# A change to a kernel

A Trainium2 kernel in Tile. Each change is traced through the code before it is run; then its result is given, and at the end why.

## The inputs

From the reference program:

~~~python
D_MODEL = 1024
BATCH = 1
SEQ = 512
DEPTH = 1
HEAD_DIM = 64
SB_HEADS = 8
DIL_PAIRS = ((128, 1), (512, 4), (2048, 16))
DIL_HEADS_PER_GROUP = 4
DIL_HEADS = DIL_HEADS_PER_GROUP * len(DIL_PAIRS)
SB_WIDTH = SB_HEADS * HEAD_DIM
DIL_WIDTH = DIL_HEADS * HEAD_DIM
DIL_OUT_WIDTH = DIL_HEADS_PER_GROUP * HEAD_DIM
IN_WIDTH = 3 * SB_WIDTH + 3 * DIL_WIDTH + 2 * D_MODEL
D_FF = ((8 * D_MODEL + 3 * 256 - 1) // (3 * 256)) * 256
Q_BLOCK = 128
RMS_EPS = 1e-6
ALIBI_MAX_BIAS = 8.0
SPLITS = tuple(int(c) for c in np.cumsum([SB_WIDTH, SB_WIDTH, SB_WIDTH, DIL_WIDTH, DIL_WIDTH, DIL_WIDTH, D_MODEL]))
kernel_name = "hybrid_stickbreak_dilated_gated"
_drawn_inputs = setup_inputs
def setup_inputs(seed: int = 0) -> dict:
    key = jax.random.key(seed)
    ks = jax.random.split(key, 11)
    f32 = jnp.float32
    def nrm(k, shape, fan_in):
        return jax.random.normal(k, shape, f32) * (fan_in ** -0.5)
    return {
        "x": jax.random.normal(ks[0], (BATCH, SEQ, D_MODEL), f32),
        "norm_mix_g": 1.0 + 0.01 * jax.random.normal(ks[1], (DEPTH, D_MODEL), f32),
        "w_in": nrm(ks[2], (DEPTH, D_MODEL, IN_WIDTH), D_MODEL),
        "w_sb_up": nrm(ks[3], (DEPTH, SB_WIDTH, D_MODEL), SB_WIDTH),
        "w_dil_up": nrm(ks[4], (DEPTH, DIL_OUT_WIDTH, D_MODEL), DIL_OUT_WIDTH),
        "w_out": nrm(ks[5], (DEPTH, D_MODEL, D_MODEL), D_MODEL),
        "norm_ffn_g": 1.0 + 0.01 * jax.random.normal(ks[6], (DEPTH, D_MODEL), f32),
        "w_ffn_in": nrm(ks[7], (DEPTH, D_MODEL, 2 * D_FF), D_MODEL),
        "w_ffn_out": nrm(ks[8], (DEPTH, D_FF, D_MODEL), D_FF),
        "norm_final_g": 1.0 + 0.01 * jax.random.normal(ks[9], (D_MODEL,), f32),
    }
def setup_inputs(seed=0):
    import zlib
    import numpy as np
    out = dict(_drawn_inputs(seed))
    spreads = {}
    factors = {'norm_mix_g': 8.0, 'norm_ffn_g': 7.821, 'norm_final_g': 5.701}
    for name, (base, spread) in spreads.items():
        noise = np.random.default_rng([zlib.crc32(name.encode()), seed]).standard_normal(out[name].shape)
        drawn = base * np.exp(spread * noise) if base else spread * noise
        out[name] = __import__('jax').numpy.asarray(drawn.astype(out[name].dtype))
    for name, factor in factors.items():
        out[name] = (out[name] * factor).astype(out[name].dtype)
    return out
~~~

## The kernel

This version passes the check below.

~~~python
import math
from contextlib import ExitStack, nullcontext
import concourse.bass as bass
import concourse.bass_isa as bass_isa
import concourse.tile as tile
from concourse import mybir
from concourse._compat import with_exitstack
from concourse.masks import make_identity
F32 = mybir.dt.float32
F32R = mybir.dt.float32r
BF16 = mybir.dt.bfloat16
AF = mybir.ActivationFunctionType
ALU = mybir.AluOpType
P = 128
S = 512
D = 1024
KD = D // P
DFF = 2816
KF = DFF // P
EPS = 1e-6
NEG = -(2.0 ** 100)
NOSYNC = mybir.DependencyInfo(mybir.DependencyClass.NoSync, mybir.DependencyReason.SCHED_ONLY)
BANKS = {"proj": 2, "att": 3}
RAW, NQ, N4, N2, NS = 3, 16, 9, 6, 4
@with_exitstack
def trunk_kernel(ctx, tc, xT, gains, w_in, w_up, w_o, w_f, w_d, bias, out):
    nc = tc.nc
    V, A, G, T = nc.vector, nc.scalar, nc.gpsimd, nc.tensor
    cp = ctx.enter_context(tc.tile_pool(name="cp", bufs=1))
    wp = ctx.enter_context(tc.tile_pool(name="wp", bufs=3))
    xp = ctx.enter_context(tc.tile_pool(name="xp", bufs=1))
    pp = ctx.enter_context(tc.tile_pool(name="pp", bufs=2, space=bass.MemoryType.PSUM))
    def pair(name):
        return pp.tile([P, 2, S], F32, tag="att", name=name, bufs=BANKS["att"])
    def bank(tag, name):
        if tag == "proj":
            return pp.tile([P, S], F32, tag=tag, name=name, bufs=BANKS[tag])
        return pair(name)[:, 0, :]
    warm = cp.tile([P, P], BF16)
    V.memset(warm, 0.0)
    pw = bank("proj", "warm")
    for _ in range(9):
        T.matmul(pw, warm, warm.unsqueeze(1).to_broadcast([P, 4, P]), start=True, stop=True)
    A.preload_act_table_set("natural_log_exp_and_others")
    chunks = []
    def add_chunks(ap, n, per):
        for i in range(n):
            chunks.append((ap[i], per))
    add_chunks(w_in, 46, 1024)
    add_chunks(w_up, 8, 768)
    add_chunks(w_o, 8, 1024)
    add_chunks(w_f, 44, 1024)
    for f in range(KD):
        for o, n in ((0, 1024), (1024, 1024), (2048, 768)):
            chunks.append((w_d[f][:, o:o + n], n))
    raws, parts = {}, {}
    state = {"dma": 0, "split": 0}
    def dma_chunk(i):
        ap, n = chunks[i]
        r = wp.tile([P, 1024], F32, tag="raw", name=f"raw{i}", bufs=RAW)
        nc.sync.dma_start(out=r[:, :n], in_=ap)
        raws[i] = r
    def split_chunk(i):
        n = chunks[i][1]
        r = raws.pop(i)
        hi = wp.tile([P, 1024], F32R, tag="whi", name=f"whi{i}")
        lo = wp.tile([P, 1024], F32R, tag="wlo", name=f"wlo{i}")
        A.copy(hi[:, :n], r[:, :n])
        V.tensor_tensor(out=lo[:, :n], in0=r[:, :n], in1=hi[:, :n].bitcast(F32), op=ALU.subtract)
        parts[i] = (hi, lo)
    def weights(i, ahead=2):
        with tc.high_priority() if i > 4 else nullcontext():
            while state["split"] <= min(i + ahead, len(chunks) - 1):
                j = state["split"]
                while state["dma"] <= min(j + 2, len(chunks) - 1):
                    dma_chunk(state["dma"])
                    state["dma"] += 1
                split_chunk(j)
                state["split"] += 1
        return parts[i]
    def mm3(ps, shi, slo, mhi, mlo, first, last):
        T.matmul(ps, shi, mhi, start=first, stop=False)
        T.matmul(ps, shi, mlo, start=False, stop=False)
        T.matmul(ps, slo, mhi, start=False, stop=last)
    def split_to(hi, lo, src):
        A.copy(hi, src)
        V.tensor_tensor(out=lo, in0=src, in1=hi.bitcast(F32), op=ALU.subtract)
    xh, xl = [], []
    sqp = ctx.enter_context(tc.tile_pool(name="sqp", bufs=2))
    gt = cp.tile([P, 24], F32)
    nc.gpsimd.dma_start(out=gt, in_=gains)
    def norm_split(k, x, gcol, hi, lo):
        g = gt[:, gcol + k:gcol + k + 1]
        i = A.mul(hi, x, g)
        V.scalar_tensor_tensor(out=lo, in0=x, scalar=g, in1=hi.bitcast(F32), op0=ALU.mult, op1=ALU.subtract)
        return i
    def norm_square(k, x, acc, name):
        sq = acc if k == 0 else sqp.tile([P, S], F32, tag="sq", name=f"sq{name}_{k}")
        A.activation(sq, x, AF.Square)
        if k:
            G.tensor_tensor(out=acc, in0=acc, in1=sq, op=ALU.add)
    attp = tc.tile_pool(name="attp", bufs=1)
    ap_ = attp.__enter__()
    def wide(name, dt=F32):
        return ap_.tile([P, 2, S], dt, tag="t4", name=name, bufs=N4)
    def small(name, dt=F32):
        return ap_.tile([P, S], dt, tag="t2", name=name, bufs=N2)
    acc1 = cp.tile([P, S], F32, tag="acc", name="acc1")
    for i in range(2):
        raws[i] = wp.tile([P, 1024], F32, tag="raw", name=f"raw{i}", bufs=RAW)
        parts[i] = tuple(wp.tile([P, 1024], F32R, tag=f"w{t}", name=f"w{t}{i}") for t in ("hi", "lo"))
    state.update(dma=2, split=2)
    xw = []
    for k in range(KD):
        if k % 2 == 0:
            cs = slice(k * P, (k + 2) * P)
            for i in range(2):
                nc.sync.dma_start(out=raws[i][:, cs], in_=w_in[i][:, cs])
                if i == 0:
                    xw.append(wide(f"x{k // 2}"))
                    nc.sync.dma_start(out=xw[-1][:, 0, :], in_=xT[k])
        else:
            nc.sync.dma_start(out=xw[-1][:, 1, :], in_=xT[k])
    for k in range(KD):
        cs = slice(k * P, (k + 2) * P)
        if k % 2 == 0:
            split_to(parts[0][0][:, cs], parts[0][1][:, cs], raws[0][:, cs])
        hi = xp.tile([P, S], F32R, tag=f"xh{k}", name=f"xh{k}")
        lo = xp.tile([P, S], F32R, tag=f"xl{k}", name=f"xl{k}")
        last_split = norm_split(k, xw[k // 2][:, k % 2, :], 0, hi, lo)
        if k % 2 == 0:
            split_to(parts[1][0][:, cs], parts[1][1][:, cs], raws[1][:, cs])
        xh.append(hi)
        xl.append(lo)
    with tc.high_priority():
        for x in xw:
            i = A.activation(x, x, AF.Square)
            tc.add_manual_dep(i.ins, last_split.ins.name, NOSYNC, reason="issue order")
        V.tensor_tensor(out=xw[0], in0=xw[0], in1=xw[1], op=ALU.add)
        V.tensor_tensor(out=xw[2], in0=xw[2], in1=xw[3], op=ALU.add)
        V.tensor_tensor(out=xw[0], in0=xw[0], in1=xw[2], op=ALU.add)
        V.tensor_tensor(out=acc1, in0=xw[0][:, 0, :], in1=xw[0][:, 1, :], op=ALU.add)
    ident = cp.tile([P, P], F32)
    make_identity(nc, ident)
    idb = cp.tile([P, P], BF16)
    V.tensor_copy(idb, ident)
    ones = cp.tile([P, P], F32)
    G.memset(ones, 1.0)
    mh = cp.tile([P, 8], F32)
    G.memset(mh, -0.5)
    tri0 = small("tri0")[:, :P]
    G.memset(tri0, -1.0)
    G.affine_select(out=tri0, in_=tri0, pattern=[[-1, P]], compare_op=ALU.is_ge, fill=0.0, base=0, channel_multiplier=1)
    tri = cp.tile([P, P], F32R)
    V.tensor_copy(tri, tri0)
    mask0 = small("mask0")[:, :2 * P].rearrange("p (a b) -> p a b", a=2)
    G.memset(mask0, NEG)
    G.affine_select(out=mask0, in_=mask0, pattern=[[0, 2], [-1, P]], compare_op=ALU.is_ge, fill=0.0, base=0, channel_multiplier=1)
    mask = cp.tile([P, 2, P], BF16)
    V.tensor_copy(mask, mask0)
    def blk(t, kind, c):
        if kind == 0:
            return t[:, c * P:(c + 1) * P]
        return t.rearrange("p (i c) -> p c i", c=4)[:, c, :]
    def row_factors(acc, sq, n, name, ps=None):
        if ps is None:
            ps = bank("att", f"ss{name}")
        for t in (acc, sq):
            for j in range(n if t is not None else 0):
                T.matmul(ps[:, j:j + 1], blk(t, j // 4, j % 4), ones[:, 0:1], start=t is acc and j == 0,
                         stop=t is sq or sq is None, skip_group_check=True)
        ms = cp.tile([P, 8], F32, tag="ms", name=f"ms{name}")
        V.tensor_scalar(out=ms[:, :n], in0=ps[:, :n], scalar1=1.0 / D, scalar2=EPS, op0=ALU.mult, op1=ALU.add)
        r = cp.tile([P, 8], F32, tag="r", name=f"r{name}")
        G.tensor_tensor(out=r[:, :n], in0=ms[:, :n], in1=mh[:, :n], op=ALU.pow)
        return r
    def broadcast_rows(r, c0, n, name, ps=None):
        dg = sqp.tile([P, S], F32, tag="sq", name=f"dg{name}")
        for c in range(n):
            d = dg[:, c * P:(c + 1) * P]
            if c % 2:
                A.mul(d, ident, r[:, c:c + 1])
            else:
                V.tensor_scalar_mul(d, ident, r[:, c:c + 1])
        if ps is None:
            ps = bank("att", f"rb{name}")
        T.matmul(ps[:, :n * P], ones, dg[:, :n * P], start=True, stop=True)
        return ps
    ticks, steps = [0], []
    free = [0] * BANKS["att"]
    def can_take():
        return min(free) <= ticks[0]
    def take(name):
        assert can_take()
        free.remove(min(free))
        free.append(1 << 30)
        return pair(name)
    def give(after):
        free.remove(1 << 30)
        free.append(ticks[0] + after)
    def start(gen, after=0):
        steps.append([ticks[0] + after, gen])
    def tick(n=1):
        ticks[0] += n
        for s in list(steps):
            if (s[0]() if callable(s[0]) else ticks[0] >= s[0]):
                try:
                    w = next(s[1])
                    s[0] = w if callable(w) else ticks[0] + w
                except StopIteration:
                    steps.remove(s)
    rows = {}
    def row_steps():
        p = take("rows")
        with tc.high_priority():
            rows["r1"] = row_factors(acc1, None, 8, "1", p[:, 0, :])
        yield 7
        give(3)
        with tc.high_priority():
            rbp = broadcast_rows(rows["r1"], 0, 4, "1", p[:, 1, :])
            rows["rb"] = cp.tile([P, S], F32, tag="rb", name="rb1")
            V.tensor_copy(rows["rb"], rbp)
    ci = [0]
    def next_weights(ahead=2):
        w = weights(ci[0], ahead)
        ci[0] += 1
        return w
    def product(ps, mh_, ml_, w, nk, first=True, last=True, k0=0, between={}):
        hi, lo = w
        for k in range(nk):
            cs = slice(k * P, (k + 1) * P)
            mm3(ps, hi[:, cs], lo[:, cs], mh_[k0 + k], ml_[k0 + k], first and k == 0, last and k == nk - 1)
            tick()
            if k in between:
                with tc.high_priority():
                    between[k]()
    def proj_feature(name, scale=None, ps=None, blocks=False):
        if ps is None:
            ps = bank("proj", f"pj{name}")
            product(ps, xh, xl, next_weights(), KD)
        rb = rows["rb"]
        o = ap_.tile([P, S], F32, tag="qk", name=name, bufs=NQ)
        view = (lambda t, out=False: t.rearrange("p (c i) -> p i c" if out else "p (i c) -> p i c", c=4)) if blocks else (lambda t, out=False: t)
        with tc.high_priority():
            if scale is None:
                V.tensor_tensor(out=view(o, True), in0=view(ps), in1=view(rb), op=ALU.mult)
            else:
                V.scalar_tensor_tensor(out=view(o, True), in0=view(ps), scalar=scale, in1=view(rb), op0=ALU.mult, op1=ALU.mult)
        return o
    def proj_token(name, kind, wide_, pairs=0):
        v = ap_.tile([P, 4, wide_], F32, tag=name, name=name)
        nk = 1024 // wide_
        if wide_ == 512:
            banks = []
            for i in range(pairs):
                while not can_take():
                    tick()
                p = take(f"pv{name}{i}")
                banks += [p[:, 0, :], p[:, 1, :]]
            banks += [bank("proj", f"pv{name}{c}") for c in range(len(banks), 4)]
            order = [(j, c) for j in range(KD // nk) for c in range(4)]
            w = {}
        else:
            w = {0: next_weights(), 1: next_weights(1)}
            order = [(j, c) for c in range(4) for j in range(KD // nk)]
            banks = {}
        for j, c in order:
            if j not in w:
                w[j] = next_weights()
            if c not in banks if wide_ != 512 else False:
                banks[c] = bank("proj", f"pv{name}{c}")
            ps = banks[c][:, :wide_]
            whi, wlo = w[j]
            for i in range(nk):
                k = j * nk + i
                cs = slice(i * wide_, (i + 1) * wide_)
                mm3(ps, blk(xh[k], kind, c), blk(xl[k], kind, c), whi[:, cs], wlo[:, cs], k == 0, k == KD - 1)
                tick()
            if j == KD // nk - 1:
                with tc.high_priority():
                    A.mul(v[:, c, :], ps, rows["r1"][:, 4 * kind + c:4 * kind + c + 1])
        for i in range(pairs if wide_ == 512 else 0):
            give(4)
        return v
    o_hi, o_lo = {}, {}
    def split_out(i, name, src):
        if i < 4:
            hi = ap_.tile([P, S], F32R, tag=f"oh{name}", name=f"oh{name}")
            lo = ap_.tile([P, S], F32R, tag=f"ol{name}", name=f"ol{name}")
        else:
            hi, lo = (ap_.tile([P, S], F32R, tag="st", name=f"o{t}{name}", bufs=NS) for t in "hl")
        split_to(hi, lo, src)
        o_hi[i], o_lo[i] = hi, lo
    hs = [slice(0, 64), slice(64, 128)]
    def sb_pair(n, q, k, v, hb, done):
        def scores(name, parts):
            ps = take(f"z{n}{name}")
            for i, (a, o) in enumerate(parts):
                for h in range(2):
                    T.matmul(ps[:, h, o:o + S - a * P], k[hs[h], a * P:(a + 1) * P], q[hs[h], a * P:], start=i == 0, stop=False, skip_group_check=True)
            for h in range(2):
                diag = ps[:, h, :].rearrange("p (a b) -> p a b", b=P)
                diag = diag[:, 0:4:3, :] if len(parts) == 2 else diag[:, 0:1, :]
                T.matmul(diag, idb, mask[:, :len(parts)], start=False, stop=False, skip_group_check=True)
            return ps
        def breaks(name, ps, w):
            new = wide if w == S else lambda nm, dt=F32: small(nm, dt).rearrange("p (h q) -> p h q", h=2)
            ps = ps[:, :, :w]
            t, hi, lo = new(f"t{n}{name}"), new(f"h{n}{name}", F32R), new(f"l{n}{name}", F32R)
            A.activation(t, ps, AF.Abs)
            A.activation(t, t, AF.Exp, scale=-1.0)
            A.activation(t, t, AF.Ln, bias=1.0)
            V.scalar_tensor_tensor(out=t, in0=ps, scalar=0.0, in1=t, op0=ALU.max, op1=ALU.add)
            split_to(hi, lo, t)
            return ps, t, hi, lo, lambda: new(f"e{n}{name}")
        def weigh(ps, t, hi, lo, new):
            for m in (hi, lo):
                for h in range(2):
                    T.matmul(ps[:, h, :], tri, m[:, h, :], start=False, stop=m is lo, skip_group_check=True)
            e = new()
            A.activation(e, ps, AF.Exp)
            return e
        def side(o, lhs, rhs, first):
            for h in range(2):
                T.matmul(o[hs[h]], lhs(h), rhs[:, h, :], start=first, stop=False, skip_group_check=True)
        yield can_take
        bx = breaks("x", scores("x", [(1, 0), (3, 384)]), S)
        t0 = ticks[0]
        yield 2
        yield can_take
        by = breaks("y", scores("y", [(2, 0)]), 256)
        yield 2
        yield can_take
        bz = breaks("z", scores("z", [(0, 0)]), S)
        t1 = ticks[0]
        yield max(14 - (t1 - t0), 1)
        ex = weigh(*bx)
        give(4)
        yield max(t1 + 14 - ticks[0], 3)
        ey = weigh(*by)
        give(4)
        yield 4
        ez = weigh(*bz)
        give(4)
        val = lambda a: lambda h: v()[:, a, (hb + h) * 64:(hb + h + 1) * 64]
        one = lambda h: ones[:, :64]
        yield lambda: v() is not None
        yield can_take
        pb = take(f"b{n}")
        side(pb[:, 1, 0:384], one, bx[1][:, :, 0:384], True)
        side(pb[:, 1, 384:512], one, bx[1][:, :, 384:512], False)
        side(pb[:, 0, 256:512], one, by[1], True)
        f = wide(f"f{n}").rearrange("p a b -> p (a b)")[:, 256:1024]
        A.activation(f, pb.rearrange("p a b -> p (a b)")[:, 256:1024], AF.Exp, scale=-1.0)
        side(pb[:, 0, 0:256], val(2), ey, False)
        done.append(n)
        yield 3
        yield can_take
        pa = take(f"a{n}")
        side(pa[:, 1, 0:384], val(1), ex[:, :, 0:384], True)
        side(pa[:, 1, 384:512], val(3), ex[:, :, 384:512], False)
        side(pa[:, 0, :], val(0), ez, True)
        o = small(f"o{n}")
        A.copy(o[:, :P], pa[:, 0, :P])
        V.tensor_tensor(out=o[:, P:], in0=pa[:, 0, P:], in1=f[:, 256:640], op=ALU.mult)
        V.tensor_tensor(out=o[:, P:], in0=pa[:, 1, 0:384], in1=o[:, P:], op=ALU.add)
        V.tensor_tensor(out=o[:, 256:], in0=o[:, 256:], in1=f[:, 0:256], op=ALU.mult)
        V.tensor_tensor(out=o[:, 256:], in0=pb[:, 0, 0:256], in1=o[:, 256:], op=ALU.add)
        V.tensor_tensor(out=o[:, 384:], in0=o[:, 384:], in1=f[:, 640:768], op=ALU.mult)
        V.tensor_tensor(out=o[:, 384:], in0=pa[:, 1, 384:512], in1=o[:, 384:], op=ALU.add)
        give(6)
        give(6)
        split_out(n, f"s{n}", o)
    def by_token(t):
        return t.rearrange("p h (c i) -> p h i c", c=4)
    def by_block(t):
        return t.rearrange("p h (i c) -> p h i c", c=4)
    def dil_pair(n, q, k, v):
        cb = [slice(c * P, (c + 1) * P) for c in range(4)]
        tl = [None] * 4
        for g in (1, 2, 0, 3):
            yield can_take
            ps = take(f"d{n}{g}")
            gq, c0 = g % 3, g // 3
            for c in range(c0, 4):
                for h in range(2):
                    T.matmul(ps[:, h, cb[c]], k[gq][hs[h], cb[c - c0]], q[gq][hs[h], cb[c]], start=True, stop=True)
            tl[g] = wide(f"p{n}{g}")
            vt = lambda y: y[:, :, c0 * P:].rearrange("p h (c i) -> p h c i", i=P)
            V.tensor_tensor(out=vt(tl[g]), in0=vt(ps), in1=bt[:, 2 * n:2 * n + 2, g, :].unsqueeze(2).to_broadcast([P, 2, 4 - c0, P]), op=ALU.add)
            give(5)
            yield 4
        t0, t1, t2, t3 = tl
        m, mb = wide(f"m{n}"), wide(f"mb{n}")
        V.tensor_tensor(out=mb, in0=t1, in1=t2, op=ALU.max)
        V.tensor_tensor(out=by_block(m), in0=by_block(t0), in1=by_token(mb), op=ALU.max)
        V.tensor_tensor(out=m[:, :, P:], in0=m[:, :, P:], in1=t3[:, :, P:], op=ALU.max)
        flat = lambda y: y.rearrange("p h s -> p (h s)")
        G.partition_all_reduce(flat(mb), flat(m), P, bass_isa.ReduceOp.max)
        for g in (1, 2, 0, 3):
            t = tl[g]
            if g in (1, 2):
                V.tensor_tensor(out=by_token(t), in0=by_token(t), in1=by_block(mb), op=ALU.subtract)
                A.activation(t, t, AF.Exp)
            else:
                s = slice(P * (g // 3), S)
                V.tensor_tensor(out=t[:, :, s], in0=t[:, :, s], in1=mb[:, :, s], op=ALU.subtract)
                A.activation(t[:, :, s], t[:, :, s], AF.Exp)
        V.tensor_tensor(out=m, in0=t1, in1=t2, op=ALU.add)
        V.tensor_tensor(out=by_block(mb), in0=by_block(t0), in1=by_token(m), op=ALU.add)
        V.tensor_tensor(out=mb[:, :, P:], in0=mb[:, :, P:], in1=t3[:, :, P:], op=ALU.add)
        yield 36
        yield lambda: v() is not None
        yield can_take
        pn = take(f"n{n}")
        for g in (1, 2, 0, 3):
            o = pn[:, int(g in (1, 2)), :]
            for c in range(g // 3, 4):
                for h in range(2):
                    cl = (2 * n + h) * 64
                    T.matmul(o[hs[h], cb[c]], v()[g % 3][:, c - g // 3, cl:cl + 64], tl[g][hs_all, h, cb[c]],
                             start=g < 2 and c == 0, stop=g > 1 and c == 3, skip_group_check=True)
        yield can_take
        pl = take(f"dl{n}")[:, 0, :]
        for h in range(2):
            T.matmul(pl[hs[h]], ones[:, :64], mb[:, h, :], start=True, stop=True)
        rl, nb = small(f"rl{n}"), small(f"nb{n}")
        A.copy(nb, pn[:, 1, :])
        V.reciprocal(rl, pl)
        nt = small(f"nt{n}")
        one = lambda t: t.unsqueeze(1)
        V.tensor_tensor(out=by_block(one(nt)), in0=by_block(one(pn[:, 0, :])), in1=by_token(one(nb)), op=ALU.add)
        V.tensor_tensor(out=rl, in0=nt, in1=rl, op=ALU.mult)
        give(6)
        give(6)
        split_out(4 + n, f"d{n}", rl)
    hs_all = slice(0, P)
    vals = {}
    done = []
    bt = None
    def sb_all():
        for n in range(4):
            yield lambda: f"k{n}" in vals
            yield 4
            yield from sb_pair(n, vals[f"q{n}"], vals[f"k{n}"], lambda: vals.get("vs"), 2 * n, done)
    def dil_all():
        nonlocal bt
        yield lambda: len(done) == 4
        bt = ap_.tile([P, 4, 512], F32, tag="vs", name="bt").rearrange("p a (b c) -> p a b c", b=4)
        nc.gpsimd.dma_start(out=bt.rearrange("p a b c -> p (a b c)"), in_=bias)
        yield 12
        for n in range(2):
            yield lambda: f"dk{n}2" in vals
            yield 4
            yield from dil_pair(n, [vals[f"dq{n}{g}"] for g in range(3)], [vals[f"dk{n}{g}"] for g in range(3)], lambda: vals.get("vd"))
    def project(n):
        vals[f"q{n}"] = proj_feature(f"sq{n}", 0.125)
        vals[f"k{n}"] = proj_feature(f"sk{n}")
    def project_dil(n):
        for g in range(3):
            vals[f"dq{n}{g}"] = proj_feature(f"dq{g}{n}", 0.125, blocks=g > 0)
            vals[f"dk{n}{g}"] = proj_feature(f"dk{g}{n}", blocks=g > 0)
    pf = take("first")
    first = [pf[:, i, :] for i in range(2)]
    w = [next_weights(1 - i) for i in range(2)]
    for j in range(KD):
        for i in range(2):
            cs = slice(j * P, (j + 1) * P)
            mm3(first[i], w[i][0][:, cs], w[i][1][:, cs], xh[j], xl[j], j == 0, j == KD - 1)
    def first_steps():
        yield from row_steps()
        give(3)
        vals["q0"] = proj_feature("sq0", 0.125, first[0])
        vals["k0"] = proj_feature("sk0", None, first[1])
    start(first_steps(), 10)
    start(sb_all())
    start(dil_all())
    vals["vs"] = proj_token("vs", 0, 512, 1)
    project(1)
    project(2)
    project_dil(0)
    project(3)
    vd = [proj_token("vd0", 0, 256)]
    v12 = proj_token("vd12", 1, 512, 1)
    vals["vd"] = vd + [v12[:, :, 0:256], v12[:, :, 256:512]]
    project_dil(1)
    gs, gd = [], []
    for f in range(KD):
        gs.append(proj_feature(f"gs{f}"))
        gd.append(proj_feature(f"gd{f}"))
    while steps:
        tick()
    mhi, mlo = [], []
    for f in range(KD):
        whi, wlo = next_weights()
        pu = pair(f"up{f}")
        p1, p2 = pu[:, 0, :], pu[:, 1, :]
        product(p1, o_hi, o_lo, (whi, wlo), 4)
        product(p2, o_hi, o_lo, (whi[:, 512:], wlo[:, 512:]), 2, k0=4)
        A.activation(gs[f], gs[f], AF.Sigmoid)
        A.activation(gd[f], gd[f], AF.Sigmoid)
        V.tensor_tensor(out=gs[f], in0=p1, in1=gs[f], op=ALU.mult)
        V.tensor_tensor(out=gd[f], in0=p2, in1=gd[f], op=ALU.mult)
        V.tensor_tensor(out=gs[f], in0=gs[f], in1=gd[f], op=ALU.add)
        hi = xp.tile([P, S], F32R, tag=f"xh{f}", name=f"mh{f}")
        lo = xp.tile([P, S], F32R, tag=f"xl{f}", name=f"ml{f}")
        split_to(hi, lo, gs[f])
        mhi.append(hi)
        mlo.append(lo)
    attp.__exit__(None, None, None)
    fp = ctx.enter_context(tc.tile_pool(name="fp", bufs=1))
    x2, uh, ul = [], [], []
    acc2 = cp.tile([P, S], F32, tag="acc", name="acc2")
    xall = fp.tile([P, KD, S], F32)
    for f in range(KD):
        x = xall[:, f, :]
        nc.gpsimd.dma_start(out=x, in_=xT[f])
        ps = bank("proj", f"po{f}")
        product(ps, mhi, mlo, next_weights(), KD)
        V.tensor_tensor(out=x, in0=ps, in1=x, op=ALU.add)
        hi = fp.tile([P, S], F32R, tag=f"uh{f}", name=f"uh{f}")
        lo = fp.tile([P, S], F32R, tag=f"ul{f}", name=f"ul{f}")
        norm_split(f, x, 8, hi, lo)
        norm_square(f, x, acc2, "2")
        x2.append(x)
        uh.append(hi)
        ul.append(lo)
    def row_sums():
        rows["r2"] = row_factors(acc2, None, 4, "2")
    def row_spread():
        rows["rb2"] = cp.tile([P, S], F32, tag="rb", name="rb2")
        V.tensor_copy(rows["rb2"], broadcast_rows(rows["r2"], 0, 4, "2"))
    hh, hl = [], []
    for i in range(KF):
        pf = pair(f"pf{i}")
        with tc.manual_schedule(engines={mybir.EngineType.PE}) if i == 0 else nullcontext():
            product(pf[:, 0, :], uh, ul, next_weights(), KD)
            product(pf[:, 1, :], uh, ul, next_weights(), KD, between={} if i else {0: row_sums, 6: row_spread})
        rb2 = rows["rb2"]
        ab = fp.tile([P, 2, S], F32, tag="fab", name=f"fab{i}", bufs=2)
        V.tensor_tensor(out=ab, in0=pf, in1=rb2.unsqueeze(1).to_broadcast([P, 2, S]), op=ALU.mult)
        a = ab[:, 0, :]
        A.activation(a, a, AF.Silu)
        V.tensor_tensor(out=a, in0=a, in1=ab[:, 1, :], op=ALU.mult)
        if i < KD:
            hi = xp.tile([P, S], F32R, tag=f"xh{i}", name=f"hh{i}")
            lo = xp.tile([P, S], F32R, tag=f"xl{i}", name=f"hl{i}")
        else:
            hi = fp.tile([P, S], F32R, tag=f"hh{i}", name=f"hh{i}")
            lo = fp.tile([P, S], F32R, tag=f"hl{i}", name=f"hl{i}")
        split_to(hi, lo, a)
        hh.append(hi)
        hl.append(lo)
    acc3 = cp.tile([P, S], F32, tag="acc", name="acc3")
    def finish_block(f, ps, cs):
        x = x2[f][:, cs]
        V.tensor_tensor(out=x, in0=ps[:, cs], in1=x, op=ALU.add)
        if f < KD - 1:
            sq = acc3 if f == 0 else sqp.tile([P, S], F32, tag="sq", name=f"sq3_{f}")
            A.activation(sq, x, AF.Square)
            if f:
                G.tensor_tensor(out=acc3, in0=acc3, in1=sq, op=ALU.add)
        else:
            A.activation(lsq[:, cs], x, AF.Square)
        A.mul(x, x, gt[:, 16 + f:17 + f])
    for f in range(KD - 1):
        ps = bank("proj", f"pd{f}")
        for j, nk in ((0, 8), (8, 8), (16, 6)):
            product(ps, hh, hl, next_weights(), nk, j == 0, j == 16, k0=j)
        finish_block(f, ps, slice(0, S))
    ws = [next_weights(2 - j) for j in range(3)]
    lsq = sqp.tile([P, S], F32, tag="sq", name="lsq")
    hs = S // 2
    def scale_rows(half, rb3, parts):
        cs = slice(half * hs, (half + 1) * hs)
        if half:
            rs3 = sqp.tile([P, S], F32, tag="sq", name="rs3")[:, :hs]
            A.copy(rs3, rb3)
        for eng, f, n in parts:
            y = xall[:, f:f + n, cs]
            if eng is G:
                for j in range(n):
                    G.tensor_tensor(out=y[:, j], in0=y[:, j], in1=rs3, op=ALU.mult)
                continue
            V.tensor_tensor(out=y, in0=y, in1=rb3.unsqueeze(1).to_broadcast([P, n, hs]), op=ALU.mult)
        for i, (_, f, n) in enumerate(parts):
            (nc.scalar if half and i % 2 else nc.sync).dma_start(out=out[half, :, f:f + n, :], in_=xall[:, f:f + n, cs])
    def half_sums(half):
        cs = slice(half * hs, (half + 1) * hs)
        rows[half] = row_factors(acc3[:, cs], lsq[:, cs], 2, f"3{half}")
    def half_spread(half):
        return broadcast_rows(rows[half], 0, 2, f"3{half}")[:, :hs]
    def first_half():
        scale_rows(0, half_spread(0), [(V, 0, 2), (V, 2, 2), (V, 4, 2), (V, 6, 2)])
    order = tc.manual_schedule(engines={mybir.EngineType.PE})
    order.__enter__()
    for half in range(2):
        cs = slice(half * hs, (half + 1) * hs)
        ps = bank("proj", f"pd7{half}")
        for w, j, nk in zip(ws, (0, 8, 16), (8, 8, 6)):
            product(ps[:, cs], [t[:, cs] for t in hh], [t[:, cs] for t in hl], w, nk, j == 0, j == 16, k0=j,
                    between={0: {5: lambda: half_sums(0)}, 8: {6: first_half}}.get(j, {}) if half else {})
        finish_block(KD - 1, ps, cs)
    pw = bank("proj", "warm2")
    for _ in range(4):
        T.matmul(pw, warm, warm.unsqueeze(1).to_broadcast([P, 4, P]), start=True, stop=True)
    half_sums(1)
    scale_rows(1, half_spread(1), [(V, 0, 1), (V, 1, 2), (V, 3, 2), (G, 6, 2), (V, 5, 1)])
    order.__exit__(None, None, None)
def _layout(inputs, np):
    def feature(w, cols):
        k = w.shape[0] // P
        return w[:, cols].reshape(k, P, P).transpose(1, 0, 2).reshape(P, k * P)
    def token(w, wide):
        n = D * wide // (P * 1024)
        return list(w.reshape(n, D // (P * n), P, wide).transpose(0, 2, 1, 3).reshape(n, P, 1024))
    def fb(c0, i):
        return slice(c0 + i * P, c0 + (i + 1) * P)
    w = inputs["w_in"][0]
    ch = []
    def sb(n):
        return [feature(w, fb(0, n)), feature(w, fb(512, n))]
    def dil(n):
        return [feature(w, fb(c, 2 * g + n)) for g in range(3) for c in (1536, 2304)]
    ch += sb(0) + token(w[:, 1024:1536], 512) + sb(1) + sb(2) + dil(0) + sb(3)
    ch += token(w[:, 3072:3328], 256) + token(w[:, 3328:3840], 512) + dil(1)
    for f in range(KD):
        ch.append(feature(w, fb(3840, f)))
        ch.append(feature(w, fb(4864, f)))
    wf, wd = inputs["w_ffn_in"][0], inputs["w_ffn_out"][0]
    fch = []
    for i in range(KF):
        fch.append(feature(wf, fb(0, i)))
        fch.append(feature(wf, fb(DFF, i)))
    up = [np.concatenate([feature(inputs["w_sb_up"][0], fb(0, f)), feature(inputs["w_dil_up"][0], fb(0, f))], axis=1) for f in range(KD)]
    gains = [inputs[n].reshape(KD, P).transpose(1, 0) for n in ("norm_mix_g", "norm_ffn_g", "norm_final_g")]
    return {
        "in_xT_dram": inputs["x"][0].transpose(1, 0).reshape(KD, P, S),
        "in_gains_dram": np.concatenate(gains, axis=1),
        "in_w_in_dram": np.stack(ch),
        "in_w_up_dram": np.stack(up),
        "in_w_out_dram": np.stack([feature(inputs["w_out"][0], fb(0, f)) for f in range(KD)]),
        "in_w_ffn_in_dram": np.stack(fch),
        "in_w_ffn_out_dram": np.stack([feature(wd, fb(0, f)) for f in range(KD)]),
    }
def _alibi(np):
    slopes = np.exp2(-8.0 * np.arange(1, 13, dtype=np.float32) / np.float32(12)).astype(np.float32)
    kk, qq = np.arange(P)[:, None], np.arange(P)[None, :]
    t = np.zeros((P, 4, 4, P), np.float32)
    for h in range(4):
        same = (kk % 4) == (qq % 4)
        cases = [
            (slopes[h], qq - kk, qq >= kk, 1),
            (slopes[4 + h], qq - kk, qq >= kk, 4),
            (slopes[8 + h], qq // 4 - kk // 4, same & (qq >= kk), 16),
            (slopes[h], P + qq - kk, kk >= qq, 1),
        ]
        for g, (sl, dist, ok, dil) in enumerate(cases):
            t[:, h, g, :] = np.where(ok, -(sl * (dist * dil).astype(np.float32)), np.float32(-1e30))
    return t.reshape(P, 16 * P)
def kernel(**inputs):
    import numpy as np
    import concourse.bacc as bacc
    from concourse.bass_utils import run_bass_kernel_spmd
    inputs = {n: np.asarray(a) for n, a in inputs.items()}
    arrays = {n: np.ascontiguousarray(a) for n, a in _layout(inputs, np).items()}
    arrays["in_bias_dram"] = _alibi(np)
    nc = bacc.Bacc("TRN2", target_bir_lowering=False, num_devices=1)
    args = [nc.dram_tensor(n, a.shape, mybir.dt.from_np(a.dtype), kind="ExternalInput").ap() for n, a in arrays.items()]
    args.append(nc.dram_tensor("out_0_dram", (2, P, KD, S // 2), F32, kind="ExternalOutput").ap())
    with tile.TileContext(nc, schedule_with_timeline_sim=True) as tc:
        trunk_kernel(tc, *args)
    r = run_bass_kernel_spmd(nc, [arrays], core_ids=[0])
    got = r.results[0]["out_0_dram"]
    return np.ascontiguousarray(got.transpose(0, 3, 2, 1)).reshape(1, S, D)
~~~

## The check

Each version is built for the chip and then run in the instruction-level simulator with its race detector on. The run must end, and the outputs must be finite and agree with the reference within bounds. A version can fail by a data race, a semaphore race, a deadlock, NaN or inf, wrong values, a read of memory that it has not written, or a refusal by the build. The simulator fills memory that was never written with NaN and refuses most reads of bytes that still belong to an earlier tile. Tile gives a tile its slot at its first write; tiles of one tag take their slots in the order in which the code first writes them, while other ready work may be reordered; a deadlock over slots is found when the kernel is built.

## Change 1, to the kernel above

~~~diff
--- before.py
+++ after.py
@@ -22,6 +22,17 @@
 NOSYNC = mybir.DependencyInfo(mybir.DependencyClass.NoSync, mybir.DependencyReason.SCHED_ONLY)
 BANKS = {"proj": 2, "att": 3}
 RAW, NQ, N4, N2, NS = 3, 16, 9, 6, 4
+HALVES = [0, 4, 1, 5, 2, 6, 3, 7]
+PARTS = [range(0, 6), range(6, 12), range(12, 18), range(18, 22)]
+FFN = []
+for _i in range(KF):
+    FFN.append(("in", _i))
+    if _i >= 6:
+        _p, _j = divmod(_i - 6, 6)
+        _n = [1, 1, 1, 1, 2, 2][_j] if _p < 2 else 2
+        _done = sum(1 for _s in FFN if _s[0] == "out" and _s[1] == _p)
+        FFN += [("out", _p, _f) for _f in range(_done, _done + _n)]
+FFN += [("out", 3, _f) for _f in range(KD)]
 @with_exitstack
 def trunk_kernel(ctx, tc, xT, gains, w_in, w_up, w_o, w_f, w_d, bias, out):
     nc = tc.nc
@@ -45,34 +56,64 @@
     chunks = []
     def add_chunks(ap, n, per):
         for i in range(n):
-            chunks.append((ap[i], per))
+            chunks.append(("plain", ap[i], per))
     add_chunks(w_in, 46, 1024)
     add_chunks(w_up, 8, 768)
-    add_chunks(w_o, 8, 1024)
-    add_chunks(w_f, 44, 1024)
-    for f in range(KD):
-        for o, n in ((0, 1024), (1024, 1024), (2048, 768)):
-            chunks.append((w_d[f][:, o:o + n], n))
+    for f in HALVES:
+        chunks.append(("plain", w_o[f], 1024))
+    for step in FFN:
+        if step[0] == "in":
+            i = step[1]
+            chunks += [("A1", w_f[2 * i], 1024), ("S23", w_f[2 * i + 1], 1024), ("S1", None, 1024), ("S4", None, 512)]
+        else:
+            _, p, f = step
+            chunks.append(("plain", w_d[f][:, PARTS[p][0] * P:PARTS[p][-1] * P + P], len(PARTS[p]) * P))
     raws, parts = {}, {}
     state = {"dma": 0, "split": 0}
     def dma_chunk(i):
-        ap, n = chunks[i]
-        r = wp.tile([P, 1024], F32, tag="raw", name=f"raw{i}", bufs=RAW)
-        nc.sync.dma_start(out=r[:, :n], in_=ap)
+        kind, ap, n = chunks[i]
+        if kind == "S23":
+            r = fpool[0].tile([P, 3, S], F32, tag="rawu", name=f"rawu{i}", bufs=2)
+            nc.sync.dma_start(out=r[:, 1:3, :].rearrange("p a n -> p (a n)"), in_=ap)
+        elif ap is not None:
+            r = wp.tile([P, 1024], F32, tag="raw", name=f"raw{i}", bufs=RAW)
+            nc.sync.dma_start(out=r[:, :n], in_=ap)
+        else:
+            return
         raws[i] = r
     def split_chunk(i):
-        n = chunks[i][1]
-        r = raws.pop(i)
-        hi = wp.tile([P, 1024], F32R, tag="whi", name=f"whi{i}")
-        lo = wp.tile([P, 1024], F32R, tag="wlo", name=f"wlo{i}")
-        A.copy(hi[:, :n], r[:, :n])
-        V.tensor_tensor(out=lo[:, :n], in0=r[:, :n], in1=hi[:, :n].bitcast(F32), op=ALU.subtract)
+        kind, _, n = chunks[i]
+        if i < len(chunks) - 1:
+            hi = wp.tile([P, 1024], F32R, tag="whi", name=f"whi{i}")
+            lo = wp.tile([P, 1024], F32R, tag="wlo", name=f"wlo{i}")
+        else:
+            pair_ = fpool[0].tile([P, 2, S], F32R, tag="s23", name=f"w{i}", bufs=1)
+            hi, lo = pair_[:, 0, :], pair_[:, 1, :]
         parts[i] = (hi, lo)
+        hi, lo = hi[:, :n], lo[:, :n]
+        if kind == "plain":
+            r = raws.pop(i)[:, :n]
+        elif kind == "A1":
+            r = raws[i]
+        elif kind == "S23":
+            u = raws[i]
+            V.tensor_tensor(out=u[:, 0, :], in0=u[:, 1, :], in1=u[:, 2, :], op=ALU.add)
+            r = raws["S23"] = fpool[0].tile([P, 2, S], F32, tag="s23", name=f"s23{i}", bufs=1)
+            V.tensor_tensor(out=r, in0=u[:, 0:2, :], in1=raws[i - 1][:, :S].unsqueeze(1).to_broadcast([P, 2, S]), op=ALU.add)
+        elif kind == "S1":
+            r = raws.pop(i - 1)[:, 0:3:2, :]
+        else:
+            r = fpool[0].tile([P, S], F32, tag="s4", name=f"s4{i}", bufs=1)
+            V.tensor_tensor(out=r, in0=raws["S23"][:, 0, :], in1=raws.pop(i - 3)[:, S:], op=ALU.add)
+        if kind in ("S23", "S1"):
+            hi, lo = (t.rearrange("p (a n) -> p a n", a=2) for t in (hi, lo))
+        A.copy(hi, r)
+        V.tensor_tensor(out=lo, in0=r, in1=hi.bitcast(F32), op=ALU.subtract)
     def weights(i, ahead=2):
         with tc.high_priority() if i > 4 else nullcontext():
             while state["split"] <= min(i + ahead, len(chunks) - 1):
                 j = state["split"]
-                while state["dma"] <= min(j + 2, len(chunks) - 1):
+                while state["dma"] <= min(j + (2 if chunks[j][0] == "plain" else 4), len(chunks) - 1):
                     dma_chunk(state["dma"])
                     state["dma"] += 1
                 split_chunk(j)
@@ -87,6 +128,7 @@
         V.tensor_tensor(out=lo, in0=src, in1=hi.bitcast(F32), op=ALU.subtract)
     xh, xl = [], []
     sqp = ctx.enter_context(tc.tile_pool(name="sqp", bufs=2))
+    fpool = [None]
     gt = cp.tile([P, 24], F32)
     nc.gpsimd.dma_start(out=gt, in_=gains)
     def norm_split(k, x, gcol, hi, lo):
@@ -162,7 +204,7 @@
         if kind == 0:
             return t[:, c * P:(c + 1) * P]
         return t.rearrange("p (i c) -> p c i", c=4)[:, c, :]
-    def row_factors(acc, sq, n, name, ps=None):
+    def row_factors(acc, sq, n, name, ps=None, eps=None):
         if ps is None:
             ps = bank("att", f"ss{name}")
         for t in (acc, sq):
@@ -170,7 +212,13 @@
                 T.matmul(ps[:, j:j + 1], blk(t, j // 4, j % 4), ones[:, 0:1], start=t is acc and j == 0,
                          stop=t is sq or sq is None, skip_group_check=True)
         ms = cp.tile([P, 8], F32, tag="ms", name=f"ms{name}")
-        V.tensor_scalar(out=ms[:, :n], in0=ps[:, :n], scalar1=1.0 / D, scalar2=EPS, op0=ALU.mult, op1=ALU.add)
+        if eps is None:
+            V.tensor_scalar(out=ms[:, :n], in0=ps[:, :n], scalar1=1.0 / D, scalar2=EPS, op0=ALU.mult, op1=ALU.add)
+        else:
+            V.scalar_tensor_tensor(out=ms[:, :n], in0=ps[:, :n], scalar=1.0 / D, in1=eps, op0=ALU.mult, op1=ALU.add)
+        if name == "2":
+            rows["eps"] = cp.tile([P, 4], F32, tag="eps", name="eps")
+            V.tensor_scalar_mul(rows["eps"], ms[:, :4], EPS)
         r = cp.tile([P, 8], F32, tag="r", name=f"r{name}")
         G.tensor_tensor(out=r[:, :n], in0=ms[:, :n], in1=mh[:, :n], op=ALU.pow)
         return r
@@ -509,68 +557,139 @@
         mlo.append(lo)
     attp.__exit__(None, None, None)
     fp = ctx.enter_context(tc.tile_pool(name="fp", bufs=1))
-    x2, uh, ul = [], [], []
+    fpool[0] = fp
+    hs = S // 2
     acc2 = cp.tile([P, S], F32, tag="acc", name="acc2")
     xall = fp.tile([P, KD, S], F32)
-    for f in range(KD):
+    fh, fl = [], []
+    B11, B21, T3, V2, U1, T4, B22 = range(7)
+    def forms(j):
+        raw = fp.tile([P, 7, hs], F32, tag="form", name=f"form{j}")
+        b12 = fp.tile([P, hs], F32, tag="b12", name=f"b12{j}")
+        hi = fp.tile([P, 7, hs], F32R, tag=f"fh{j}", name=f"fh{j}")
+        lo = fp.tile([P, 7, hs], F32R, tag=f"fl{j}", name=f"fl{j}")
+        for o, k, c in ((raw[:, B11, :], j, 0), (raw[:, B21, :], j + 4, 0), (raw[:, B22, :], j + 4, hs), (b12, j, hs)):
+            A.mul(o, xall[:, k, c:c + hs], gt[:, 8 + k:9 + k])
+        split_to(hi[:, 0:2, :], lo[:, 0:2, :], raw[:, 0:2, :])
+        V.tensor_tensor(out=raw[:, T3, :], in0=raw[:, B22, :], in1=b12, op=ALU.subtract)
+        V.tensor_tensor(out=raw[:, U1, :], in0=raw[:, B11, :], in1=b12, op=ALU.subtract)
+        V.scalar_tensor_tensor(out=raw[:, V2, :], in0=raw[:, B22, :], scalar=-1.0, in1=raw[:, U1, :], op0=ALU.mult, op1=ALU.subtract)
+        V.scalar_tensor_tensor(out=raw[:, T4, :], in0=raw[:, V2, :], scalar=-1.0, in1=raw[:, B21, :], op0=ALU.mult, op1=ALU.subtract)
+        split_to(hi[:, 2:, :], lo[:, 2:, :], raw[:, 2:, :])
+        fh.append(hi)
+        fl.append(lo)
+    for f in HALVES:
         x = xall[:, f, :]
         nc.gpsimd.dma_start(out=x, in_=xT[f])
         ps = bank("proj", f"po{f}")
         product(ps, mhi, mlo, next_weights(), KD)
-        V.tensor_tensor(out=x, in0=ps, in1=x, op=ALU.add)
-        hi = fp.tile([P, S], F32R, tag=f"uh{f}", name=f"uh{f}")
-        lo = fp.tile([P, S], F32R, tag=f"ul{f}", name=f"ul{f}")
-        norm_split(f, x, 8, hi, lo)
+        with tc.high_priority():
+            V.tensor_tensor(out=x, in0=ps, in1=x, op=ALU.add)
         norm_square(f, x, acc2, "2")
-        x2.append(x)
-        uh.append(hi)
-        ul.append(lo)
+        if f >= 4:
+            forms(f - 4)
     def row_sums():
         rows["r2"] = row_factors(acc2, None, 4, "2")
     def row_spread():
         rows["rb2"] = cp.tile([P, S], F32, tag="rb", name="rb2")
         V.tensor_copy(rows["rb2"], broadcast_rows(rows["r2"], 0, 4, "2"))
-    hh, hl = [], []
-    for i in range(KF):
+    def scale_residual():
+        inv = sqp.tile([P, S], F32, tag="sq", name="inv")
+        V.reciprocal(inv, rows["rb2"])
+        for f in range(0, KD, 2):
+            V.tensor_tensor(out=xall[:, f:f + 2, :], in0=xall[:, f:f + 2, :], in1=inv.unsqueeze(1).to_broadcast([P, 2, S]), op=ALU.mult)
+    hh, hl = {}, {}
+    def hidden(i):
         pf = pair(f"pf{i}")
-        with tc.manual_schedule(engines={mybir.EngineType.PE}) if i == 0 else nullcontext():
-            product(pf[:, 0, :], uh, ul, next_weights(), KD)
-            product(pf[:, 1, :], uh, ul, next_weights(), KD, between={} if i else {0: row_sums, 6: row_spread})
+        pa, psum, pr = pf[:, 0, :hs], pf[:, 1, :hs], pf[:, 1, hs:]
+        w = {}
+        def times(ps, unit, half, form, ks=range(4), first=False, last=False):
+            hi, lo = w[unit]
+            for k in ks:
+                cs = slice(half * S + k * P, half * S + (k + 1) * P)
+                xhi, xlo = fh[k][:, form, :], fl[k][:, form, :]
+                T.matmul(ps, hi[:, cs], xhi, start=first and k == 0, stop=False, skip_group_check=True)
+                T.matmul(ps, hi[:, cs], xlo, start=False, stop=False, skip_group_check=True)
+                T.matmul(ps, lo[:, cs], xhi, start=False, stop=last and k == 3, skip_group_check=True)
+        def kept(ps, name):
+            t = fp.tile([P, hs], F32, tag=f"kept{name}", name=f"{name}{i}")
+            with tc.high_priority():
+                A.copy(t, ps)
+            return t
+        w[0] = next_weights()
+        if i == 0:
+            w[1] = next_weights()
+            times(pa, 0, 0, B11, range(3), first=True)
+            times(psum, 0, 1, B21, range(3), first=True)
+            times(pr, 1, 1, T3, range(3))
+            times(pa, 0, 0, B11, [3])
+            q1 = kept(pa, "q1")
+            times(psum, 0, 1, B21, [3], last=True)
+            times(pr, 1, 1, T3, [3])
+            q7 = kept(pr, "q7")
+            times(pa, 1, 0, V2)
+            wv = kept(pa, "wv")
+            with tc.high_priority():
+                row_sums()
+        else:
+            times(pa, 0, 0, B11, first=True)
+            q1 = kept(pa, "q1")
+            times(psum, 0, 1, B21, first=True, last=True)
+            w[1] = next_weights()
+            times(pa, 1, 0, V2)
+            wv = kept(pa, "wv")
+            times(pr, 1, 1, T3)
+            q7 = kept(pr, "q7")
+        w[2] = next_weights()
+        if i == 0:
+            times(pr, 2, 1, T4, last=True)
+            times(pa, 2, 0, U1)
+            yv = kept(pa, "yv")
+            with tc.high_priority():
+                row_spread()
+        else:
+            times(pa, 2, 0, U1)
+            yv = kept(pa, "yv")
+            times(pr, 2, 1, T4, last=True)
+        w[3] = next_weights()
+        times(pa, 3, 0, B22, last=True)
+        g = fp.tile([P, S], F32, tag="g", name=f"g{i}", bufs=2)
+        u = fp.tile([P, S], F32, tag="u", name=f"u{i}", bufs=2)
         rb2 = rows["rb2"]
-        ab = fp.tile([P, 2, S], F32, tag="fab", name=f"fab{i}", bufs=2)
-        V.tensor_tensor(out=ab, in0=pf, in1=rb2.unsqueeze(1).to_broadcast([P, 2, S]), op=ALU.mult)
-        a = ab[:, 0, :]
-        A.activation(a, a, AF.Silu)
-        V.tensor_tensor(out=a, in0=a, in1=ab[:, 1, :], op=ALU.mult)
-        if i < KD:
-            hi = xp.tile([P, S], F32R, tag=f"xh{i}", name=f"hh{i}")
-            lo = xp.tile([P, S], F32R, tag=f"xl{i}", name=f"hl{i}")
-        else:
-            hi = fp.tile([P, S], F32R, tag=f"hh{i}", name=f"hh{i}")
-            lo = fp.tile([P, S], F32R, tag=f"hl{i}", name=f"hl{i}")
-        split_to(hi, lo, a)
-        hh.append(hi)
-        hl.append(lo)
+        V.tensor_tensor(out=g[:, :hs], in0=psum, in1=q1, op=ALU.add)
+        V.tensor_tensor(out=g[:, :hs], in0=g[:, :hs], in1=rb2[:, :hs], op=ALU.mult)
+        V.scalar_tensor_tensor(out=u[:, hs:], in0=q7, scalar=-1.0, in1=yv, op0=ALU.mult, op1=ALU.subtract)
+        V.scalar_tensor_tensor(out=u[:, :hs], in0=pr, scalar=-1.0, in1=wv, op0=ALU.mult, op1=ALU.subtract)
+        V.tensor_tensor(out=g[:, hs:], in0=pa, in1=rb2[:, hs:], op=ALU.mult)
+        A.activation(g, g, AF.Silu)
+        V.tensor_tensor(out=g, in0=g, in1=u, op=ALU.mult)
+        n = i % 12
+        if n < KD:
+            hi = xp.tile([P, S], F32R, tag=f"xh{n}", name=f"hh{i}")
+            lo = xp.tile([P, S], F32R, tag=f"xl{n}", name=f"hl{i}")
+        else:
+            hi = fp.tile([P, S], F32R, tag=f"hh{n}", name=f"hh{i}")
+            lo = fp.tile([P, S], F32R, tag=f"hl{n}", name=f"hl{i}")
+        split_to(hi, lo, g)
+        hh[i], hl[i] = hi, lo
     acc3 = cp.tile([P, S], F32, tag="acc", name="acc3")
-    def finish_block(f, ps, cs):
-        x = x2[f][:, cs]
-        V.tensor_tensor(out=x, in0=ps[:, cs], in1=x, op=ALU.add)
+    lsq = fp.tile([P, S], F32, tag="lsq", name="lsq")
+    def down(f, p, w, cs=slice(0, S)):
+        ps = bank("proj", f"pd{p}{f}")[:, cs]
+        ks = PARTS[p]
+        product(ps, [hh[k][:, cs] for k in ks], [hl[k][:, cs] for k in ks], w, len(ks))
+        x = xall[:, f, cs]
+        V.tensor_tensor(out=x, in0=ps, in1=x, op=ALU.add)
+        if p < 3:
+            return
         if f < KD - 1:
             sq = acc3 if f == 0 else sqp.tile([P, S], F32, tag="sq", name=f"sq3_{f}")
-            A.activation(sq, x, AF.Square)
+            A.activation(sq[:, cs], x, AF.Square)
             if f:
-                G.tensor_tensor(out=acc3, in0=acc3, in1=sq, op=ALU.add)
+                G.tensor_tensor(out=acc3[:, cs], in0=acc3[:, cs], in1=sq[:, cs], op=ALU.add)
         else:
             A.activation(lsq[:, cs], x, AF.Square)
         A.mul(x, x, gt[:, 16 + f:17 + f])
-    for f in range(KD - 1):
-        ps = bank("proj", f"pd{f}")
-        for j, nk in ((0, 8), (8, 8), (16, 6)):
-            product(ps, hh, hl, next_weights(), nk, j == 0, j == 16, k0=j)
-        finish_block(f, ps, slice(0, S))
-    ws = [next_weights(2 - j) for j in range(3)]
-    lsq = sqp.tile([P, S], F32, tag="sq", name="lsq")
-    hs = S // 2
     def scale_rows(half, rb3, parts):
         cs = slice(half * hs, (half + 1) * hs)
         if half:
@@ -587,20 +706,26 @@
             (nc.scalar if half and i % 2 else nc.sync).dma_start(out=out[half, :, f:f + n, :], in_=xall[:, f:f + n, cs])
     def half_sums(half):
         cs = slice(half * hs, (half + 1) * hs)
-        rows[half] = row_factors(acc3[:, cs], lsq[:, cs], 2, f"3{half}")
+        rows[half] = row_factors(acc3[:, cs], lsq[:, cs], 2, f"3{half}", eps=rows["eps"][:, 2 * half:2 * half + 2])
     def half_spread(half):
         return broadcast_rows(rows[half], 0, 2, f"3{half}")[:, :hs]
-    def first_half():
-        scale_rows(0, half_spread(0), [(V, 0, 2), (V, 2, 2), (V, 4, 2), (V, 6, 2)])
     order = tc.manual_schedule(engines={mybir.EngineType.PE})
     order.__enter__()
+    for step in FFN:
+        if step[0] == "in":
+            hidden(step[1])
+            if step[1] == 1:
+                scale_residual()
+        elif step[1] < 3 or step[2] < 4:
+            down(step[2], step[1], next_weights())
+    ws = [next_weights(3 - j) for j in range(4)]
     for half in range(2):
-        cs = slice(half * hs, (half + 1) * hs)
-        ps = bank("proj", f"pd7{half}")
-        for w, j, nk in zip(ws, (0, 8, 16), (8, 8, 6)):
-            product(ps[:, cs], [t[:, cs] for t in hh], [t[:, cs] for t in hl], w, nk, j == 0, j == 16, k0=j,
-                    between={0: {5: lambda: half_sums(0)}, 8: {6: first_half}}.get(j, {}) if half else {})
-        finish_block(KD - 1, ps, cs)
+        for f in range(4, KD):
+            down(f, 3, ws[f - 4], slice(half * hs, (half + 1) * hs))
+            if half and f == 4:
+                half_sums(0)
+            if half and f == 6:
+                scale_rows(0, half_spread(0), [(V, 0, 2), (V, 2, 2), (V, 4, 2), (V, 6, 2)])
     pw = bank("proj", "warm2")
     for _ in range(4):
         T.matmul(pw, warm, warm.unsqueeze(1).to_broadcast([P, 4, P]), start=True, stop=True)
~~~

### Trace

1. Hunks in order.
 - Constants: `HALVES`, `PARTS`, and `FFN`, an interleaved list of "in" and "out" steps.
 - Chunks gain kinds. Each "in" step has four (A1, S23, S1, S4); each "out" step has one `w_d` slice of 768 or 512 columns.
 - `dma_chunk`/`split_chunk`: new tags `rawu` (2), `s23` (1), `s4` (1) in `fp`. The last chunk's parts live in `s23`.
 - `weights`: DMA runs up to 4 chunks ahead for non-plain kinds.
 - `row_factors`: `eps` operand and `rows["eps"]`.
 - FFN: `forms` (`form`, `b12`, `fh`, `fl`), `hidden` over two PSUM banks of `pf`, hidden slots modulo 12, `down` by part, `scale_residual`, and the final four features by halves.

2. `FFN` by hand. For i=6..11, p=0 and the counts 1,1,1,1,2,2 give 8 outs. For i=12..17 the same gives p=1. For i=18..21, p=2 with 2 each gives 8. Then p=3 has 8. Parts 0–5, 6–11, 12–17 and 18–21 are all produced before their first "out". The chunk list and the consuming loop walk the same `FFN`, so `ci` stays aligned. The `w_o` order and the `po` loop both use `HALVES`.

3. Hidden slots, `n = i % 12`. Hidden 12 takes slot 0, last read by part 0, whose outs end after in 11. Hidden 18 takes slot 6, last read by part 1, finished after in 17. Hidden 12–17 sit in slots 0–5 while 18–21 take 6–9. No live value is displaced.

4. The algebra. Call the gate halves A11, A12 and the up halves A21, A22. `split_chunk` gives u0 = A21+A22, then s23 = [A11+A21+A22, A11+A21]. S1's `[:, 0:3:2, :]` gives [A21+A22, A22], and S4 = s23[0]+A12. Forms: T3=B22−B12, U1=B11−B12, V2=−B22−B11+B12, T4=−V2−B21.
 - Gate, first half: psum+q1 = A12·B21+A11·B11. Correct.
 - wv = A11·B11+(A11+A21+A22)·V2, yv = wv+(A21+A22)·U1, and the final pa = yv+S4·B22. The A11 coefficients are B11+V2+B22 = B12; A12 has B22; A21 and A22 have V2+U1+B22 = 0. Correct gate, second half.
 - u first = −pr−wv with pr=(A11+A21)·T3+A22·T4. A11: −T3−B11−V2 = 0. A21: −T3−V2 = B11. A22: −T4−V2 = B21. Correct.
 - u second = −q7−yv. A11: −T3−B11−V2 = 0. A21: −T3−V2−U1 = B12. A22: −V2−U1 = B22. Correct.

5. PSUM bits. `psum` and `pr` share the second bank of `pf`; does `pr`, which never has `start`, pick up old data? `times(psum, ..., first=True)` starts first in both branches, and PE is under `manual_schedule`. The Trainium skill's PSUM page says that a first matmul clears the bits over its whole 2 KiB bank, so `pr`'s first write overwrites and later ones add. At i=0 three k steps of `psum` come first and k=3 follows without `start`; nothing clears `pr` in between.

6. `pa` is read in mid-group by `kept`, then accumulated further. A synchronised read of a partial sum is allowed by that same page, and Tile orders the ACT read against the next PE write. VectorE writes nothing into `pa`. Each V instruction has one PSUM input: `psum` with `q1`, `pr` with `wv`, `pa` with `rb2`.

7. The up branch is not multiplied by rb2. Is that an error? `scale_residual` divides xall by rb2 after hidden 1, before any `down`, so the stream is the true one over rb2. The final epsilon must then be EPS/rb2², which is EPS·ms; `rows["eps"] = ms*EPS` supplies it, with columns 2·half to 2·half+2 matching the token blocks. The scale cancels.

8. Weight slots, three of `whi`/`wlo`. In hidden i>0 each `next_weights()` splits two ahead into the slot of the preceding unit, whose matmuls are already traced. At i=0 two calls come together: chunk 63 causes chunk 65 to be split into chunk 62's slot while 62's matmuls are still untraced. Could this deadlock? The slot's release depends on all of 62's accessors, traced later or not. Those matmuls need only chunks 62 and 63 and the forms; chunk 65 is first needed at `times(pa, 3, ...)`, after all of them in PE order. The kept copies and row sums do not need 65 either. The chain has no cycle.

9. Raw slots, three. At an S4 split with two outs next, A1, out, out and the next A1 want four. The fourth DMA waits for S4's own V add, which reads data already loaded: `raws["S23"][:, 0, :]` and A1's upper half. Later `raw` DMAs queue behind it, yet that add needs none of them. After in 21 four outs are requested; each waits on an earlier split in a forward chain. `s23` is released by the S4 add before the next S23 or the last chunk's `pair_`.

10. Names before use: `fpool[0]` is set after `attp` exits. The last up chunk is 53, with splits to 55 and DMA to 57; the first S23 is 63, so `None` is never used. In `rawu`, rows 1–2 come from the DMA and row 0 from V before its read. `form` has all seven rows written before the second `split_to`; `HALVES` makes x[j] ready before `forms(j)` at j+4. For ws, chunks L−4..L−2 fill three slots and L−1 goes to `s23`.

11. SBUF in bytes per partition, at the FFN phase.
 - fp: rawu 12288, s23 4096, s4 2048, xall 16384, form 7168, b12 1024, fh+fl 57344, kept 4096, g 4096, u 4096, hh+hl 16384, lsq 2048; sum 131072.
 - wp 36864, xp 32768, sqp 4096.
 - cp: warm 256, gt 96, acc 2048, ident 512, idb 256, ones 512, mh 32, tri 512, mask 512, ms 32, r 32, rb 2048, eps 32; sum 6880.
 - Total 211680 against about 208 KiB: about 1,200 bytes remain. It fits narrowly, provided the builder reserves little more. PSUM stays at 2+6 banks.

12. Tail: `half_sums(0)` runs in half 1 after f=4, when half 0 of all features is done. Each `sq[:, cs]` is written and read over the same cs; lsq half 1 is written before `half_sums(1)`. The reuse of names such as `pd34` is decided by no printed line, but slots go by tag.

13. Weighing. The riskiest access is `pr` accumulating in a bank started only by `psum`; `times(psum, ..., first=True)` closes it. The remaining doubts are the narrow SBUF margin, the early slot request at i=0, and rounding growth from the seven-product form, whose operands keep the hi/lo split. No fault follows from the printed lines; the forecast is a pass.

Verdict before the run: it passes the check (chance of passing: 79 in 100).

### Result

The version passed the check. It also gave the right result on a Trainium2 chip.

## Why change 1 passed

A near version deadlocked:

~~~text
DeadlockException: Deadlock detected!
Tile whi181_6617 (needed by I-6619, InstTensorCopy from kernel.py::106) is waiting for a slot of tag 'whi' of pool 'wp' (bufs=3); all of that tag's slots are held by whi178_6567, whi179_6591, whi180_6613.
If the tiles on a line above must be live at the same time, raise bufs= for their tag or give some of them another tag.
  line 792, in kernel: with tile.TileContext(nc, schedule_with_timeline_sim=True) as tc:
~~~

From that version to this one:

~~~diff
--- before.py
+++ after.py
@@ -84,6 +84,10 @@
     def split_chunk(i):
         kind, _, n = chunks[i]
-        hi = wp.tile([P, 1024], F32R, tag="whi", name=f"whi{i}")
-        lo = wp.tile([P, 1024], F32R, tag="wlo", name=f"wlo{i}")
+        if i < len(chunks) - 1:
+            hi = wp.tile([P, 1024], F32R, tag="whi", name=f"whi{i}")
+            lo = wp.tile([P, 1024], F32R, tag="wlo", name=f"wlo{i}")
+        else:
+            pair_ = fpool[0].tile([P, 2, S], F32R, tag="s23", name=f"w{i}", bufs=1)
+            hi, lo = pair_[:, 0, :], pair_[:, 1, :]
         parts[i] = (hi, lo)
         hi, lo = hi[:, :n], lo[:, :n]
~~~

The near version broke in the tail. `ws = [next_weights(3 - j) for j in range(4)]` keeps four weight pairs alive, because both halves read `ws[f - 4]`. Tags `whi` and `wlo` have `bufs=3`. The chunks number 46+8+8+88+32 = 182, so `ws` holds chunks 178 to 181. The first of those calls has an ahead of 3 and splits through 181 at once.

The near version drew 181 from `whi` too. Its message has `whi181` waiting while `whi178`, `whi179` and `whi180` hold every slot. Those three are freed only in half 1, yet half 0, whose matmuls `manual_schedule` keeps first on PE, already needs `ws[3]`, so waiting cannot resolve it. The waiting InstTensorCopy is likely `A.copy(hi, r)`, the first write of `hi`.

Here `if i < len(chunks) - 1:` sends only chunk 181 to `pair_` under `s23`, leaving three tiles for three slots. `s23` has one slot, but its last earlier tile, `s23` of hidden 21, is finished with by the S4 add, which does not depend on chunk 181. Chunk 181 is 512 wide, so each half of `pair_` holds it exactly.

The rule comes from the message and the code: tiles of one tag that must live together cannot outnumber its `bufs`.

The trace in hindsight. The deciding step is 10: "chunks L−4..L−2 fill three slots and L−1 goes to s23". With L = 182 these are 178 to 180 and 181, the tiles in the near version's message. Step 9 supplies the other half, the release of `s23` by the S4 add. Step 13 ranked the accumulation in `pr` as the riskiest access and left this one out.

The counts in steps 2, 3 and 10, the products of step 4 and the 211680 bytes of step 11 recount correctly.

Step 11's "provided the builder reserves little more" and step 12's reuse of `pd34` rested on lines not printed; the passing build settles both. It also settles the early slot request of step 8. The chip run bears out the sums in `pr`.

To carry over. When a change keeps several prefetched tiles of one tag for repeated use, count those alive together against the tag's `bufs`. If one is moved to another tag, check that the slot it takes is freed by work that does not need it.
